# Two residual sequence-mixing blocks followed by a top-k expert layer

A Trainium2 kernel in Tile, and a series of changes to it. Each change is traced through the code, then its result is given.

The kernel keeps 256 tokens of 1024 channels on chip, channels on the partitions, and runs two blocks and then a dense evaluation of the expert layer gated by a top-k choice. The weights of the linear layers stream through `wf` by DMA, are split into a high part `wh` and a low part `wl`, and each of their products is built from three matmuls that accumulate in PSUM. PSUM is shared by two tags of four slots, `b` through `ps` and `d` through `psd`, while `_Slots` hands out named SBUF tags in three size classes. Linear layers and norms are generators, and strings such as `START` interleave their steps in the code. The order in which the code reads and writes tiles sets the dependencies, and a tile that finds its tag full waits until an earlier tile of that tag has had its last access.

## The inputs

The reference program's inputs, by name, type and shape:

~~~text
x: float32 [1, 256, 1024]
c: float32 [1, 1024]
ctx: float32 [1, 256, 1024]
c_ctx: float32 [1024]
w_mod: float32 [1, 1024, 6144]
b_mod: float32 [1, 6144]
norm1_w: float32 [1, 1024]
w_in: float32 [1, 1024, 3584]
ret_decay_f: float32 [1, 8]
ret_decay_b: float32 [1, 8]
w_ret_out: float32 [1, 1024, 1024]
w_four_out: float32 [1, 512, 1024]
w_branch_gate: float32 [1, 1024, 2048]
b_branch_gate: float32 [1, 2048]
w_out: float32 [1, 1024, 1024]
norm2_w: float32 [1, 1024]
w_up: float32 [1, 1024, 5632]
conv_w: float32 [1, 3, 5632]
conv_b: float32 [1, 5632]
w_down: float32 [1, 2816, 1024]
final_norm_w: float32 [1024]
norm1_g_2: float32 [1, 1024]
w_in_2: float32 [1, 1024, 5896]
rw_mu_2: float32 [1, 1792]
rw_w0_2: float32 [1, 512]
rw_w_up_2: float32 [1, 64, 512]
rw_a0_2: float32 [1, 512]
rw_a_up_2: float32 [1, 64, 512]
rw_g_up_2: float32 [1, 128, 512]
rw_k_k_2: float32 [1, 512]
rw_k_a_2: float32 [1, 512]
rw_r_k_2: float32 [1, 8, 64]
rw_gn_w_2: float32 [1, 512]
rw_gn_b_2: float32 [1, 512]
ml_conv_q_w_2: float32 [1, 4, 512]
ml_conv_q_b_2: float32 [1, 512]
ml_conv_k_w_2: float32 [1, 4, 512]
ml_conv_k_b_2: float32 [1, 512]
ml_b_i_2: float32 [1, 4]
ml_b_f_2: float32 [1, 4]
ml_norm_w_2: float32 [1, 512]
gate_b_2: float32 [1, 2048]
p_rw_2: float32 [1, 512, 1024]
p_ml_2: float32 [1, 512, 1024]
w_out_2: float32 [1, 1024, 1024]
norm2_g_2: float32 [1, 1024]
peer_w_q_2: float32 [1, 1024, 2048]
peer_sub_keys_2: float32 [1, 8, 2, 128, 128]
peer_u_2: float32 [1, 16384, 1024]
peer_v_2: float32 [1, 16384, 1024]
final_g_2: float32 [1024]
~~~

## The kernel

This version passes the check below. Parts that the changes do not touch are left out, as marked.

~~~python
import math
from contextlib import ExitStack
import numpy as np
import concourse.bass as bass
import concourse.tile as tile
from concourse import mybir
from concourse._compat import with_exitstack
F32 = mybir.dt.float32
F32R = mybir.dt.float32r
BF16 = mybir.dt.bfloat16
U32 = mybir.dt.uint32
AF = mybir.ActivationFunctionType
ALU = mybir.AluOpType
AX = mybir.AxisListType
PSUM = bass.MemoryType.PSUM
P = 128
T = 256
D = 1024
KT = D // P
NB = T // P
RH = 8
FFN = 2816
NUP = 11
TOPK = 16
PH = 8
START = "ssssmqmfmqmxnlnnn" + "fc" + "hssss" + "qfqfqf"
NUPS = (11, 11, 11, 11)
BESIDE = (("v", 1), ("o", 1), ("q", 1), ("k", 1), ("g0", 2), ("g1", 1), ("g2", 1), ("g3", 1))
EPS = 1e-6
def _blob(parts):
    cols, off, arrs = {}, 0, []
    for name, a in parts:
        a = np.asarray(a, np.float32)
        full = np.zeros((P, int(np.prod(a.shape[1:]))), np.float32)
        full[: a.shape[0]] = a.reshape(a.shape[0], -1)
        cols[name] = (off, a.shape)
        off += full.shape[1]
        arrs.append(full)
    return np.ascontiguousarray(np.concatenate(arrs, axis=1)), cols
def _consts1():
# ... lines 41 to 49 left out
    for m in range(P):
        if m % 64 < 32:
            rot[m + 32, m] = -1.0
        else:
            rot[m - 32, m] = 1.0
    al = 2 * np.pi * np.outer(t, t) / T
# ... lines 56 to 59 left out
    _DFT = np.ascontiguousarray(np.concatenate([dl[:P], dl[P:], dd], axis=1).astype(np.float32))
    c = np.arange(384)[None, :] - 128 - p[:, None]
    return [
        ("rot", rot), ("cos", cos), ("sin", sin),
        ("toepa", np.maximum(c, 0)), ("toepb", np.maximum(-c, 0)),
        ("ip1", np.tile(t + 1, (P, 1))), ("rev", np.tile(T - t, (P, 1))),
    ]
def _consts2():
# ... lines 68 to 88 left out
    return [
# ... lines 90 to 94 left out
        ("reset", np.tile((t % 64 != 0), (P, 1))),
        ("causal", p[:, None] <= p[None, :]),
    ]
def _cols(v):
    return np.asarray(v).reshape(-1, P).T
# ... lines 100 to 112 left out
def _vec2(i):
    g = lambda n: i[n + "_2"][0]
    parts = [
        ("n1g", _cols(g("norm1_g"))), ("mu", _cols(g("rw_mu"))), ("w0", _cols(g("rw_w0"))),
        ("a0", _cols(g("rw_a0"))), ("kk", _cols(g("rw_k_k"))), ("ka", _cols(g("rw_k_a"))),
        ("rk", _cols(g("rw_r_k").reshape(-1))), ("gnw", _cols(g("rw_gn_w"))), ("gnb", _cols(g("rw_gn_b"))),
        ("cqw", np.stack([_cols(g("ml_conv_q_w")[j]) for j in range(4)], axis=1)), ("cqb", _cols(g("ml_conv_q_b"))),
        ("ckw", np.stack([_cols(g("ml_conv_k_w")[j]) for j in range(4)], axis=1)), ("ckb", _cols(g("ml_conv_k_b"))),
        ("mnw", _cols(g("ml_norm_w"))), ("gb", _cols(g("gate_b"))), ("n2g", _cols(g("norm2_g"))),
        ("bi", g("ml_b_i").reshape(4, 1)), ("bf", g("ml_b_f").reshape(4, 1)),
    ]
    return parts
def _chunks(w, width=512):
    k, n = w.shape
    return np.ascontiguousarray(w.reshape(k // P, P, n // width, width).transpose(2, 1, 0, 3))
def _layout(i):
# ... lines 129 to 132 left out
    io = np.ascontiguousarray(np.stack([np.eye(P), np.ones((P, P)), np.ones((P, P)), np.tile(np.arange(P), (P, 1))], axis=1).astype(np.float32))
# ... lines 134 to 157 left out
    return a, (v1c, k1c), v2c
def pulls(work, n):
    def f():
        for _ in range(n):
            next(work, None)
    return f
class _Slots:
    def __init__(self, pool, classes):
        self.pool = pool
        self.classes = sorted(classes)
        self.free_ = {c: [f"s{c}_{i}" for i in range(n)] for c, n in classes}
        self.at = {}
    def __call__(self, shape, name, dt=F32):
        n = int(np.prod(shape[1:])) * 4
        c = next(c for c, _ in self.classes if c >= n)
        tag = self.free_[c].pop(0)
        t = self.pool.tile(shape, dt, tag=tag, name=name)
        self.at[name] = (c, tag)
        return t
    def free(self, *names):
        for n in names:
            c, tag = self.at.pop(n)
            self.free_[c].append(tag)
class _Builder:
    def __init__(self, tc, a, v1c, v2c, out, dbg):
        self.tc, self.nc, self.a, self.out, self.dbg = tc, tc.nc, a, out, dbg
        self.v1c, self.v2c = v1c, v2c
        self.busy = False
        self.ahead = []
    def dump(self, name, ap):
        if self.dbg is not None and name in self.dbg:
            self.nc.sync.dma_start(self.dbg[name], ap)
    def ps(self, name, dt=F32):
        return self.pp.tile([P, 512], dt, tag="b", name=name, bufs=4)
    def psd(self, name):
        return self.pp.tile([P, 512], F32, tag="d", name=name, bufs=4)
    def tmp(self, shape, name, dt=F32):
        n = int(np.prod(shape[1:]))
        tag, bufs = next(x[1:] for x in ((64, "t0", 8), (256, "t1", 6), (512, "t2", 4)) if x[0] >= n)
        return self.tp.tile(shape, dt, tag=tag, name=name, bufs=bufs)
    def split(self, src, h, l):
        self.nc.scalar.copy(h, src)
        self.nc.vector.tensor_sub(l, src, h.bitcast(F32))
    def weights(self, src, n=512, kts=2):
        nc = self.nc
        w = kts * n
        v = lambda t: t[:, :w].rearrange("p (k n) -> p k n", k=kts)
        wf = v(self.wp.tile([P, 1024], F32, tag="wf", name="wf", bufs=4))
        wh = v(self.wp.tile([P, 1024], F32R, tag="wh", name="wh", bufs=3))
        wl = v(self.wp.tile([P, 1024], F32R, tag="wl", name="wl", bufs=3))
        nc.sync.dma_start(wf, src)
        self.split(wf, wh, wl)
        return wh, wl
    def mm_b(self, ps, w, xs, k0, kts, c0, start, stop, n=P):
        nc, (xh, xl), (wh, wl) = self.nc, xs, w
        for k in range(kts):
            s, e = start and k == 0, stop and k == kts - 1
            p, q = wh[:, k, c0:c0 + n], wl[:, k, c0:c0 + n]
            nc.tensor.matmul(ps, p, xh[:, k0 + k, :], start=s, stop=False, skip_group_check=True)
            nc.tensor.matmul(ps, p, xl[:, k0 + k, :], start=False, stop=False, skip_group_check=True)
            nc.tensor.matmul(ps, q, xh[:, k0 + k, :], start=False, stop=e, skip_group_check=True)
    def mm_a(self, ps, w, xs, k0, kts, b, n, start, stop):
        nc, (xh, xl), (wh, wl) = self.nc, xs, w
        for k in range(kts):
            s, e = start and k == 0, stop and k == kts - 1
            x, y = xh[:, k0 + k, b * P:(b + 1) * P], xl[:, k0 + k, b * P:(b + 1) * P]
            nc.tensor.matmul(ps, x, wh[:, k, :n], start=s, stop=False)
            nc.tensor.matmul(ps, x, wl[:, k, :n], start=False, stop=False)
            nc.tensor.matmul(ps, y, wh[:, k, :n], start=False, stop=e)
    def lin(self, src, kts, n, bs=(), as_=(), beside=None):
        for _ in self.lin_units(src, kts, n, bs, as_, beside):
            pass
    def lin_units(self, src, kts, n, bs=(), as_=(), beside=None):
        pb = [[self.psd("psb").rearrange("p (a t) -> p a t", a=2) for _ in range(n // 256)] for _ in bs]
        pa = [[self.psd("psa") for _ in range(NB)] for _ in as_]
        st = min(1024 // n, kts)
        for k0 in range(0, kts, st):
            w = self.ahead.pop(0) if self.ahead else self.weights(src[:, k0:k0 + st], n, st)
            if beside is not None:
                beside()
# ... lines 238 to 244 left out
            yield
        for (_, f), pl in zip(bs, pb):
            for i, ps in enumerate(pl):
                f(ps, 2 * i)
        for (_, f), pl in zip(as_, pa):
            for b, ps in enumerate(pl):
                f(ps[:, :n], b)
    def squares(self, xt, w=None, last=0, warm=False):
        nc = self.nc
        self.pss = self.ps("pss") if self.busy else self.psd("pss")
        for k in range(KT):
            sq = self.tmp([P, T], "sq")
            nc.scalar.activation(sq, xt[:, k], AF.Square, scale=1.0 if w is None else w[:, k:k + 1])
            if k == 0 and warm:
                nc.scalar.activation(self.warm, sq[:, :1], AF.Sqrt)
            if 0 < k <= last:
                nc.vector.tensor_add(sq, sq, acc)
            acc = sq
            if k >= last:
                nc.tensor.matmul(self.pss[:, :T], self.ones, sq, start=k == last, stop=k == KT - 1)
            yield
    def rstd(self, xt, w=None, eps=None, sums=None):
        nc = self.nc
        if sums is None:
            sums = self.squares(xt, w, warm=w is not None)
        for _ in sums:
            pass
        ps = self.pss
        r = self.tmp([P, T], "rstd")
        nc.scalar.activation(r, ps[:, :T], AF.Sqrt, bias=self.eps if eps is None else eps, scale=1.0 / D)
        nc.vector.reciprocal(r, r)
        return r
    def norming(self, xt, r, mul, add, h, l):
        nc = self.nc
        for k in range(KT):
            t = self.tmp([P, T], "nt")
            nc.vector.scalar_tensor_tensor(t, xt[:, k], mul[:, k:k + 1], r, op0=ALU.mult, op1=ALU.mult)
            if add is None:
                self.split(t, h[:, k], l[:, k])
            else:
                s = add[:, k:k + 1]
                nc.scalar.activation(h[:, k], t, AF.Identity, bias=s)
                nc.vector.scalar_tensor_tensor(l[:, k], t, s, h[:, k].bitcast(F32), op0=ALU.add, op1=ALU.subtract)
            yield
    def normed(self, xt, r, mul, add):
        h, l = (self.hp.tile([P, KT, T], F32R, tag=i, name="hx" + i) for i in "hl")
        return (h, l), self.norming(xt, r, mul, add, h, l)
    def blob(self, src, cols, name, tag, width):
        t = self.cp.tile([P, width], F32, tag=tag, name=name)
        self.nc.sync.dma_start(t[:, :src.shape[1]], src)
        def get(n):
            o, shp = cols[n]
            w = int(np.prod(shp[1:]))
            ap = t[:shp[0], o:o + w]
            if len(shp) == 3:
                ap = ap.rearrange("p (a b) -> p a b", a=shp[1])
            return ap
        return get
    def rope(self, dst, scale):
        nc = self.nc
        def consume(ps, n0):
            s = self.tmp([P, 2, T], "rs")
            nc.scalar.activation(s, ps, AF.Copy, scale=scale)
            pr = self.ps("psr").rearrange("p (a t) -> p a t", a=2)
            for i in range(2):
                nc.tensor.matmul(pr[:, i], self.C1("rot"), s[:, i], start=True, stop=True)
            u = self.tmp([P, 2, T], "ru")
            nc.vector.tensor_mul(u, pr, self.C1("sin")[:, None, :].to_broadcast([P, 2, T]))
            d = dst[:, n0:n0 + 2]
            nc.vector.tensor_mul(d, s, self.C1("cos")[:, None, :].to_broadcast([P, 2, T]))
            nc.vector.tensor_add(d, d, u)
        return consume
    def block1(self, xt):
        nc, tc, a, S = self.nc, self.tc, self.a, self.S
        V = self.V1
        xct = S([P, KT, T], "xct")
        ident, ones = self.ident, self.ones
        cp = self.cp
        cs = cp.tile([P, KT, 2], F32, name="cs")
        nc.scalar.activation(cs, V("cv"), AF.Silu)
        mod = cp.tile([P, 48], F32, name="mod")
        modc = cp.tile([P, 16], F32, name="modc")
        def mod_load(j, k0):
            wf = self.wp.tile([P, 1024], F32, tag="wf", name="wf", bufs=4).rearrange("p (k n) -> p k n", k=2)
            nc.sync.dma_start(wf, a["wmod"][j][:, k0:k0 + 2])
            return wf
        csh = cp.tile([P, KT, 2], F32R, name="csh")
        csl = cp.tile([P, KT, 2], F32R, name="csl")
        self.split(cs, csh, csl)
        def mod_first(j):
            ps = self.ps("psm")
            for k0 in range(0, KT, 2):
                wh, wl = self.weights(a["wmod"][j][:, k0:k0 + 2])
                for k in range(2):
                    x, y = csh[:, k0 + k], csl[:, k0 + k]
                    nc.tensor.matmul(ps[:2], x, wh[:, k], start=k0 + k == 0, stop=False)
                    nc.tensor.matmul(ps[:2], x, wl[:, k], start=False, stop=False)
                    nc.tensor.matmul(ps[:2], y, wh[:, k], start=False, stop=k0 + k == KT - 1)
                if k0 + 2 < KT:
                    yield
            row = self.tmp([2, 512], "mrow")
            nc.scalar.copy(row, ps[:2])
            pt = self.ps("pst").rearrange("p (n c) -> p n c", c=2)
            for n in range(4):
                nc.tensor.transpose(pt[:, n, :], row[:, n * P:(n + 1) * P], ident[:2, :2])
            b = V("bmod")[:, 4 * j:4 * j + 4]
            nc.vector.tensor_add(mod[:, 4 * j:4 * j + 4], pt[:, :4, 0], b)
            nc.vector.tensor_add(modc[:, 4 * j:4 * j + 4], pt[:, :4, 1], b)
            yield
        def mod_rest():
            acc = S([P, 512], "macc")
            wf = mod_load(4, 0)
            for j in range(4, 12):
                for k0 in range(0, KT, 2):
                    w = wf
                    if k0 + 2 < KT:
                        wf = mod_load(j, k0 + 2)
                    elif j < 11:
                        wf = mod_load(j + 1, 0)
                    for k in range(2):
                        if k0 + k == 0:
                            nc.vector.tensor_scalar(acc, w[:, k], cs[:, 0, 0:1], None, op0=ALU.mult)
                        else:
                            nc.vector.scalar_tensor_tensor(acc, w[:, k], cs[:, k0 + k, 0:1], acc, op0=ALU.mult, op1=ALU.add)
                    yield
                pt = self.ps("pst")
                for n in range(4):
                    nc.tensor.matmul(pt[:, n:n + 1], acc[:, n * P:(n + 1) * P], ones[:, 0:1], start=True, stop=True)
                nc.vector.tensor_add(mod[:, 4 * j:4 * j + 4], pt[:, :4], V("bmod")[:, 4 * j:4 * j + 4])
            S.free("macc")
            yield
        rest = mod_rest()
        m1 = cp.tile([P, 2, KT], F32, name="m1")
        def scales(j):
            js = slice(4 * j, 4 * j + 4)
            for i, m in enumerate((mod, modc)):
                nc.vector.scalar_tensor_tensor(m1[:, i, js], m[:, 8 + 4 * j:12 + 4 * j], 1.0, V("n1w")[:, js], op0=ALU.add, op1=ALU.mult)
        first = mod_first(0)
        next(first)
        self.consts()
        pulls(first, 3)()
        nc.sync.dma_start(xt, a["xt"])
        first = mod_first(2)
        next(first)
        lgp = cp.tile([P, 2, 4], F32, name="lgp")
        lgr = cp.tile([P, 2, 8], F32, name="lgr")
        for i, (p, d) in enumerate((("dfp", "dfr"), ("dbp", "dbr"))):
            nc.scalar.activation(lgp[:, i], V(p), AF.Exp)
            nc.scalar.activation(lgr[:, i], V(d), AF.Exp)
        nc.vector.tensor_scalar(lgp, lgp, -1.0, None, op0=ALU.mult)
        nc.vector.tensor_scalar(lgr, lgr, -1.0, None, op0=ALU.mult)
        wl = V("wl")
        wctx = cp.tile([P, 2, 2, 8], F32, name="wctx")
# ... lines 398 to 400 left out
        nc.scalar.activation(wctx, wctx, AF.Exp)
        pulls(first, 2)()
        r = self.rstd(xt)
        next(first)
        scales(0)
        hc = tuple(S([P, KT, T], "hc" + i, F32R) for i in "hl")
# ... lines 407 to 409 left out
        def fcopy(ps, b):
            nc.scalar.copy(f[:, b], ps)
        gq = self.lin_units(a["win"][0], KT, 512, bs=[(hx, self.rope(qt, 0.125))])
        gf = self.lin_units(a["win"][6], KT, 512, as_=[(hx, fcopy)])
        second = mod_first(1), mod_first(3)
        work = {"s": soon, "m": second[0], "n": second[1], "q": gq, "f": gf}
        for i in START:
            if i == "x":
                nc.sync.dma_start(xct, a["ct"])
            elif i == "c":
                self.busy = True
                rc = self.rstd(xct)
                self.busy = False
            elif i == "h":
                scales(1)
            elif i == "l":
                self.C1 = C = self.blob(a["con1"], self.v1c[1], "con1", "blob", self.wid)
            else:
                next(work[i], None)
        late = self.norming(xct, rc, m1[:, 1], modc[:, 0:8], *hc)
        kt = S([P, 4, T], "kt")
        kw = S([P, 2, 2, 512], "kw")
        def kctx(ps, b):
            ps = ps.rearrange("p (h d) -> p h d", h=8)
            for i in range(2):
                nc.vector.tensor_mul(kw[:, i, b].rearrange("p (h d) -> p h d", h=8), ps,
                                     wctx[:, i, b, :, None].to_broadcast([P, 8, 64]))
        units = iter(range(1000))
        def beside():
            n = next(units)
            if n < 12 or n % 2 == 0:
                next(rest, None)
        self.lin(a["win"][1], KT, 512, bs=[(hx, self.rope(kt, 1.0))], as_=[(hc, kctx)], beside=pulls(late, 2))
        S.free("xct")
        v = S([P, 2, D], "v")
        vc = S([P, 2, D], "vc")
        for j in range(2):
            def copy_to(dst, j=j):
                def f(ps, b):
                    nc.scalar.copy(dst[:, b, j * 512:(j + 1) * 512], ps)
                return f
            self.lin(a["win"][2 + j], KT, 512, as_=[(hc, copy_to(vc)), (hx, copy_to(v))], beside=beside)
        S.free("hch", "hcl")
        st = S([P, 2, 4, P], "st")
        for i in range(2):
            ps = self.ps("psst").rearrange("p (a e) -> p a e", a=4)
            for h in range(RH):
                for b in range(2):
                    nc.tensor.matmul(ps[64 * (h % 2):64 * (h % 2) + 64, h // 2, :], kw[:, i, b, h * 64:(h + 1) * 64],
                                     vc[:, b, h * P:(h + 1) * P], start=b == 0, stop=b == 1)
            nc.scalar.copy(st[:, i], ps)
        S.free("kw", "vc")
        self.dump("qt", qt)
        self.dump("kt", kt)
        self.dump("st", st)
        stat = cp.tile([P, 2, RH, 2], F32, name="stat")
        o = S([P, 2, D], "o")
        for h in range(RH):
# ... lines 468 to 476 left out
            nc.scalar.activation(e, e, AF.Exp)
            nc.vector.tensor_add(e[:, 128:256], e[:, 128:256], ident)
            ps = self.ps("pssc").rearrange("p (a t) -> p a t", a=2)
            pt = self.tmp([P, 2, T], "pt")
            for j in range(2):
                nc.tensor.matmul(ps[:, j], kt[rows, h // 2, j * P:(j + 1) * P], qt[rows, h // 2, :], start=True, stop=True)
                nc.vector.tensor_mul(pt[:, j], ps[:, j], e[:, 128:384] if j == 0 else e[:, 0:256])
            po = self.ps("pso")
            for b in range(2):
# ... lines 486 to 498 left out
            def silu(ps, b, j=j):
                nc.scalar.activation(gs[:, b, j * 512:(j + 1) * 512], ps, AF.Silu)
# ... lines 501 to 504 left out
            def gates(ps, n0, j=j):
                for i in range(2):
                    n = 4 * j + n0 + i
                    nc.scalar.activation((gr if n < 8 else gf)[:, n % 8], ps[:, i], AF.Sigmoid, bias=V("bbg")[:, n:n + 1])
# ... lines 509 to 511 left out
        dl = self.wp.tile([P, 1024], F32, tag="wf", name="dl", bufs=4)
# ... lines 513 to 528 left out
        rs = cp.tile([P, 2, RH], F32, name="rs8")
# ... lines 530 to 537 left out
        roh, rol = (self.hp.tile([P, KT, T], F32R, tag=i, name="ro" + i) for i in "hl")
# ... lines 539 to 548 left out
        def half():
            yield beside()
            yield beside()
            for _ in range(2):
                for _ in range(2):
                    next(sums)
                yield beside()
        half = pulls(half(), 1)
        for j in range(2):
            def yout(ps, n0, j=j):
                for i in range(2):
                    n = 4 * j + n0 + i
                    nc.vector.scalar_tensor_tensor(xt[:, n], ps[:, i], mod[:, 16 + n:17 + n], xt[:, n], op0=ALU.mult, op1=ALU.add)
# ... lines 562 to 566 left out
        m2 = cp.tile([P, KT], F32, name="m2")
# ... lines 568 to 572 left out
        def down(j, fh, fl):
            for k in range(2):
                w = self.weights(a["wdn"][j][:, k:k + 1], D, 1)
                for n in range(8):
                    self.mm_b(acc[n // 2][:, n % 2], w, (fh[:, k:k + 1], fl[:, k:k + 1]), 0, 1, n * P,
                              j == 0 and k == 0 and n % 2 == 0, j == NUP - 1 and k == 1)
            S.free("fh%d" % j, "fl%d" % j)
# ... lines 580 to 582 left out
            def conv(ps, n0, j=j):
                cv = self.tmp([P, 2, T], "cv")
                for i in range(2):
                    n = (0 if n0 == 0 else 22) + 2 * j + i
                    nc.scalar.activation(cv[:, i], ps[:, i], AF.Identity, bias=cb[:, n:n + 1], scale=cw[:, 1, n:n + 1])
                    nc.vector.scalar_tensor_tensor(cv[:, i, 1:], ps[:, i, :T - 1], cw[:, 0, n:n + 1], cv[:, i, 1:], op0=ALU.mult, op1=ALU.add)
                    nc.vector.scalar_tensor_tensor(cv[:, i, :T - 1], ps[:, i, 1:], cw[:, 2, n:n + 1], cv[:, i, :T - 1], op0=ALU.mult, op1=ALU.add)
                act[n0] = cv
# ... lines 591 to 605 left out
    def merge(self, beside, gr, gf, one, two):
        nc, S = self.nc, self.S
        for j in range(2):
            def first(ps, n0, j=j):
                n = 4 * j + n0
                nc.vector.tensor_mul(gf[:, n:n + 2], ps, gf[:, n:n + 2])
# ... lines 612 to 616 left out
            def second(ps, n0, j=j):
                n = 4 * j + n0
                nc.vector.tensor_mul(gr[:, n:n + 2], ps, gr[:, n:n + 2])
                nc.vector.tensor_add(gr[:, n:n + 2], gr[:, n:n + 2], gf[:, n:n + 2])
                self.split(gr[:, n:n + 2], mh[:, n:n + 2], ml[:, n:n + 2])
            self.lin(one[0][j], one[1], 512, bs=[(x, second)], beside=beside)
        return mh, ml
    def block2(self, xt, C, V):
        nc, tc, a, S = self.nc, self.tc, self.a, self.S
        gp, f = self.cp, self.V1("fnw")
        c = gp.tile([P, KT], F32, name="fc")
        nc.vector.tensor_mul(c, f, f)
        nc.scalar.activation(c, c, AF.Sqrt, bias=self.eps)
        fn = gp.tile([P, KT], F32, name="fn")
# ... lines 631 to 634 left out
        def early():
            for n in ("mq", "mk", "og"):
                pre[n] = S([P, 4, T], n)
            for n in ("gr", "gf"):
                pre[n] = S([P, KT, T], n)
# ... lines 640 to 642 left out
        va = self.va = self.cp.tile([P, 2, 4, P + 1], F32, name="va")
        nc.vector.memset(va[:, :, :, P:], 1.0)
        gr, gf = pre["gr"], pre["gf"]
        def vcopy(ps, b):
            nc.scalar.copy(va[:, b, :, :P], ps.rearrange("p (h d) -> p h d", h=4))
        def osig(ps, n0):
            nc.scalar.activation(pre["og"][:, n0:n0 + 2], ps, AF.Sigmoid)
        def gates(j):
            def f(ps, n0):
                for i in range(2):
                    n = 4 * j + n0 + i
                    nc.scalar.activation((gr if n < 8 else gf)[:, n % 8], ps[:, i], AF.Sigmoid, bias=V("gb")[:, n:n + 1])
            return f
# ... lines 656 to 668 left out
        def last():
            for _ in chain:
                pass
            return self.ym
# ... lines 673 to 676 left out
        def squares():
            s = next(half)
            if s is not None:
                next(s)
                next(s)
        for j in range(2):
            def yout(ps, n0, j=j):
                n = 4 * j + n0
                nc.vector.tensor_add(xt[:, n:n + 2], ps, xt[:, n:n + 2])
# ... lines 686 to 689 left out
    def chain(self, hx, soon, xt, r, C, V):
        yield from self.rwkv(hx, soon, xt, r, C, V)
        yield from self.mlstm(C, V)
    def rwkv(self, hx, soon, xt, r, C, V):
        nc, tc, a, S = self.nc, self.tc, self.a, self.S
        ident, rp = self.ident, self.cp
        omu = rp.tile([P, 14], F32, name="omu")
        nc.vector.tensor_scalar(omu, V("mu"), -1.0, 1.0, op0=ALU.mult, op1=ALU.add)
        def shift(dst, m0):
            def consume(ps, n0):
                for i in range(2):
                    d, m = dst[:, n0 + i], m0 + n0 + i
                    nc.scalar.activation(d, ps[:, i], AF.Copy, scale=omu[:, m:m + 1])
                    nc.vector.scalar_tensor_tensor(d[:, 1:], ps[:, i, :T - 1], V("mu")[:, m:m + 1], d[:, 1:], op0=ALU.mult, op1=ALU.add)
            return consume
# ... lines 705 to 726 left out
        oka = rp.tile([P, 4], F32, name="oka")
        nc.vector.tensor_scalar(oka, V("ka"), -1.0, 1.0, op0=ALU.mult, op1=ALU.add)
        pend = rp.tile([P, 4, 4], F32, name="pend")
        sp = lambda x: x.rearrange("p (b t) -> p b t", b=2)
        for n in range(4):
# ... lines 732 to 756 left out
            yield
        S.free("lw", "at", "kkn", "zr")
        rm = C("rwmask").rearrange("p a t -> p (a t)")
        zs = [self.cp.tile([P, 4, 64], F32, name="zs%d" % i) for i in range(4)]
        nc.vector.memset(zs[0], 0.0)
        yt = S([P, 4, T], "yt")
        for b in range(2):
            bs = slice(b * P, (b + 1) * P)
            tm = {}
            for name, src in (("b", bt), ("k", zk), ("v", zv), ("q", None)):
                d = S([P, 4, P], "tm" + name)
                ps = self.ps("pstm").rearrange("p (a t) -> p a t", a=4)
                for n in range(4):
                    nc.tensor.transpose(ps[:, n], kr[:, n, b, 0] if src is None else src[:, n, bs], ident)
                nc.scalar.copy(d, ps)
                tm[name] = d.rearrange("p n d -> p (n d)")
            yield
            mts = [S([P, 4, 4, P], "mt%d" % i) for i in range(2)]
            mt = lambda h, i: mts[h // 4][:, h % 4, i]
            rt = S([P, RH, P], "rt")
            tt = S([P, RH, P], "tt")
            for h in range(RH):
                rows = slice(64 * (h % 2), 64 * (h % 2) + 64)
                ps = self.ps("psmt")
                rhs = kr[rows, h // 2, b].rearrange("p a t -> p (a t)")
                nc.tensor.matmul(ps[:, :256], bt[rows, h // 2, bs], rhs, start=True, stop=True)
                nc.tensor.matmul(ps[:, 256:], zk[rows, h // 2, bs], rhs, start=True, stop=True)
                nc.vector.tensor_mul(mts[h // 4][:, h % 4].rearrange("p (c a) t -> p c (a t)", c=2), ps.rearrange("p (c a) -> p c a", c=2),
                                     rm[:, None, :].to_broadcast([P, 2, 256]))
                if h % 4 == 3:
                    yield
            idb = ident[:, None, :].to_broadcast([P, 4, P])
            for g in range(2):
                ys = slice(4 * g, 4 * g + 4)
                nc.vector.tensor_mul(rt[:, ys], mts[g][:, :, 0], C("lev1t")[:, None, :].to_broadcast([P, 4, P]))
                nc.vector.tensor_sub(rt[:, ys], idb, rt[:, ys])
                ps = self.ps("pstt").rearrange("p (a t) -> p a t", a=4)
                for y in range(4):
                    nc.tensor.transpose(ps[:, y], rt[:, 4 * g + y], ident)
                nc.scalar.copy(tt[:, ys], ps)
            yield
            for lv in range(1, 6):
                for g in range(2):
                    ys = slice(4 * g, 4 * g + 4)
                    ps = self.ps("psq").rearrange("p (a t) -> p a t", a=4)
                    for y in range(4):
                        nc.tensor.matmul(ps[:, y], mt(4 * g + y, 0), tt[:, 4 * g + y], start=True, stop=True)
                    q = self.tmp([P, 4, P], "q")
                    nc.vector.tensor_mul(q, ps, C("lev")[:, lv - 1, None, :].to_broadcast([P, 4, P]))
                    if lv < 5:
                        p1 = self.ps("psr1").rearrange("p (a t) -> p a t", a=4)
                        for y in range(4):
                            nc.tensor.matmul(p1[:, y], rt[:, 4 * g + y], q[:, y], start=True, stop=True)
                        nc.vector.tensor_sub(tt[:, ys], tt[:, ys], p1)
                    p2 = self.ps("psr2").rearrange("p (a t) -> p a t", a=4)
                    for y in range(4):
                        nc.tensor.matmul(p2[:, y], q[:, y], rt[:, 4 * g + y], start=True, stop=True)
                    nc.vector.tensor_sub(rt[:, ys], rt[:, ys], p2)
                yield
            ktt = S([P, 4, P], "ktt")
            u = S([P, 512], "u")
            uv = S([P, 512], "uv")
            ps = self.ps("psk").rearrange("p (n t) -> p n t", n=4)
            pm = self.ps("psm2")
            for h in range(RH):
                hs = slice(h * 64, (h + 1) * 64)
                nc.tensor.matmul(ps[64 * (h % 2):64 * (h % 2) + 64, h // 2], tm["q"][:, hs], rt[:, h], start=True, stop=True)
                nc.tensor.matmul(pm[:, hs], mt(h, 2), tm["v"][:, hs], start=True, stop=True)
            nc.scalar.copy(ktt, ps)
            nc.scalar.copy(u, pm)
            pu = self.ps("psu")
            for h in range(RH):
                hs = slice(h * 64, (h + 1) * 64)
                nc.tensor.matmul(pu[:, hs], rt[:, h], u[:, hs], start=True, stop=True)
            nc.scalar.activation(uv, pu, AF.Copy, scale=-1.0)
            yield
            for half in range(2):
                ch = 2 * b + half
                tr = slice(64 * half, 64 * half + 64)
                if ch == 0:
                    nc.vector.tensor_copy(u[tr], uv[tr])
                else:
                    split2 = lambda x: x.rearrange("p (n a d) -> p a n d", n=4, a=2)
                    for i in range(2):
# ... lines 841 to 845 left out
                if ch < 3:
                    ps = self.ps("psz2").rearrange("p (n d) -> p n d", n=8)
                    for h in range(RH):
                        rows = slice(64 * (h % 2), 64 * (h % 2) + 64)
                        hs = slice(h * 64, (h + 1) * 64)
                        nc.tensor.matmul(ps[rows, h // 2], tm["k"][tr, hs], tm["v"][tr, hs], start=True, stop=False)
                        nc.tensor.matmul(ps[rows, h // 2], tm["b"][tr, hs], u[tr, hs], start=False, stop=True)
                    z = zs[ch + 1]
                    nc.vector.tensor_add(z, ps[:, :4], zs[ch])
# ... lines 855 to 857 left out
            for h in range(RH):
                rows = slice(64 * (h % 2), 64 * (h % 2) + 64)
                hs = slice(h * 64, (h + 1) * 64)
                n = h // 2
                nc.tensor.matmul(ps[rows, n], tm["v"][:, hs], mt(h, 3), start=True, stop=False)
                nc.tensor.matmul(ps[rows, n], u[:, hs], mt(h, 1), start=False, stop=False)
                for half in range(2):
                    tr = slice(64 * half, 64 * half + 64)
                    nc.tensor.matmul(ps[rows, n, tr], zs[2 * b + half][rows, n], kr[rows, n, b, 1, tr], start=False, stop=half == 1)
            nc.scalar.copy(yt[:, :, bs], ps)
            S.free("tmb", "tmk", "tmv", "tmq", "mt0", "mt1", "rt", "tt", "ktt", "u", "uv")
        S.free("kr", "bt", "zk", "zv")
        yrh = S([P, 4, T], "yrh", F32R)
        yrl = S([P, 4, T], "yrl", F32R)
# ... lines 872 to 892 left out
    def rwkv_first(self, zl, zk, z, C, V):
        nc, a, S = self.nc, self.a, self.S
        lora = self.wp.tile([P, 1024], F32, tag="wf", name="lora", bufs=4)
# ... lines 896 to 922 left out
        nr = self.cp.tile([8, T], F32, name="nr")
# ... lines 924 to 928 left out
    def ml_gates(self, hx, C, V):
# ... lines 930 to 948 left out
        rho = mp.tile([4, T], F32, name="rho")
# ... lines 950 to 952 left out
        gc = mp.tile([P, 2, 2, 4], F32, name="gc")
# ... lines 954 to 975 left out
    def mlstm(self, C, V):
# ... lines 977 to 982 left out
        den = mp.tile([P, 2, 4], F32, name="den")
        vr = mp.tile([P, 2, 4], F32, name="vr")
        stat = mp.tile([P, 2, 4, 2], F32, name="mstat")
# ... lines 986 to 1035 left out
    def residual(self, xt):
        nc = self.nc
        self.acc = [[self.ps("acc") for _ in range(2)] for _ in range(NB)]
        for b in range(NB):
            for k in range(KT):
                nc.tensor.matmul(self.acc[b][k // 4][:, k % 4 * P:(k % 4 + 1) * P], xt[:, k, b * P:(b + 1) * P], self.ident,
                                 start=k % 4 == 0, stop=False, skip_group_check=True)
    def k2(self, shape, name, dt=F32):
        return self.kp.tile(shape, dt, tag="k", name=name, bufs=6)
    def ksm(self, shape, name, dt=F32):
        return self.kp.tile(shape, dt, tag="m", name=name, bufs=8)
# ... lines 1047 to 1049 left out
        def best(v, i, x):
            nc.vector.max(v[:, 0:8], x)
            nc.vector.max_index(i[:, 0:8], v[:, 0:8], x)
            nc.vector.match_replace(x, v[:, 0:8], x, neg)
            nc.vector.max(v[:, 8:16], x)
            nc.vector.max_index(i[:, 8:16], v[:, 8:16], x)
# ... lines 1056 to 1093 left out
    def experts(self, th, tl):
        nc, a, kp = self.nc, self.a, self.kp
        ident, iota = self.ident, self.iota
        W = self.bp.tile([P, P, T], F32, name="W")
        self.pick = [kp.tile([P, 3, PH, TOPK], F32, tag="pick", name="pick%d" % b, bufs=3) for b in range(NB)]
# ... lines 1099 to 1101 left out
        late = []
        def settle(keep=0):
            while len(late) > keep:
                late.pop(0)()
        def put(ps):
            n, t0 = self.n, 4 * self.m
            if t0 < T:
                nc.scalar.activation(W[:, n:n + 2, t0:], ps[:, :, t0:], AF.Gelu)
            if t0:
                g = self.k2([P, 2, T], "g")[:, :, :t0]
                nc.scalar.activation(g, ps[:, :, :t0], AF.Gelu)
                nc.vector.tensor_mul(W[:, n:n + 2, :t0], W[:, n:n + 2, :t0], g)
            self.n += 2
        def up(between=None):
            n = self.un
            self.un += 1
            w = self.weights(a["put"][n], P, KT)
            if between is not None:
                between()
            settle()
            if n % 2 == 0:
                self.ups = self.psd("psu").rearrange("p (a t) -> p a t", a=2)
            ps = self.ups
            self.mm_b(ps[:, n % 2], w, (th, tl), 0, KT, 0, n % 2 == 0, True)
            if n % 2:
                late.append(lambda: put(ps))
        def onehot(m):
            p = pt[4 * m // P]
            ts = slice(4 * m % P, 4 * m % P + 4)
            q1 = self.k2([P, 4, P], "q1")
            q2 = self.k2([P, 4, P], "q2")
            for i in range(4):
                t = 4 * m % P + i
                nc.vector.tensor_scalar(q1[:, i], iota, p[:, 0, t:t + 1], p[:, 2, t:t + 1], op0=ALU.is_equal, op1=ALU.mult)
            nc.vector.tensor_tensor(q2, iota[:, None, :].to_broadcast([P, 4, P]), p[:, 1, ts, None].to_broadcast([P, 4, P]), op=ALU.is_equal)
            return q1, q2
        def gates(q1, q2):
            ps = self.psd("psg").rearrange("p (a t) -> p a t", a=4)
            for i in range(4):
                nc.tensor.matmul(ps[:, i], q2[:, i], q1[:, i], start=True, stop=True)
            def put():
                n, t0 = self.n, 4 * self.m
                v = W[:, :, t0:t0 + 4].rearrange("p i t -> p t i")
                if n:
                    nc.vector.tensor_mul(v[:, :, :n], ps[:, :, :n], v[:, :, :n])
                if n < P:
                    nc.scalar.copy(v[:, :, n:], ps[:, :, n:])
                self.m += 1
            return put
        todo = []
        def beside():
            while todo:
                if next(todo[0], 0) is None:
                    return
                todo.pop(0)
        for j in range(4):
            def cq(ps, n0):
                nc.scalar.copy(q[n0 // 2], ps)
            q = [self.k2([P, 2, T], "pq") for _ in range(2)]
            self.lin(a["wq"][j], KT, 512, bs=[((th, tl), cq)], beside=beside)
            while todo:
                beside()
            sk = self.wp.tile([P, 1024], F32, tag="wf", name="sk", bufs=4)[:, :512].rearrange("p (a t) -> p a t", a=4)
            nc.sync.dma_start(sk, a["skt"][:, 4 * j:4 * j + 4])
            for b in range(NB):
                ps = self.psd("psco").rearrange("p (a t) -> p a t", a=4)
                for i in range(4):
                    nc.tensor.matmul(ps[:, i], q[i // 2][:, i % 2, b * P:(b + 1) * P], sk[:, i], start=True, stop=True)
                s = self.k2([P, 4, P], "s")
                nc.scalar.copy(s, ps)
                todo.append(self.topk(s, b, j))
            for i in range(NUPS[j]):
                up(beside if i % 4 != 3 else None)
        while todo:
            up(beside)
        pt = []
        for b in range(NB):
            ps = self.psd("pspt").rearrange("p (a t) -> p a t", a=4)
            for i in range(3):
                nc.tensor.transpose(ps[:, i], self.pick[b][:, i].rearrange("p h k -> p (h k)"), ident)
            pt.append(kp.tile([P, 3, P], F32, tag="pick", name="pickt%d" % b, bufs=3))
            nc.scalar.copy(pt[b], ps[:, :3])
        G = T // 4
        left = P - self.un
        q = onehot(0)
        for m in range(G):
            def step(m=m):
                nonlocal q
                r, q = q, onehot(m + 1) if m + 1 < G else None
                settle()
                late.append(gates(*r))
            for i in range((m + 1) * left // G - m * left // G):
                up(step if i == 0 else None)
        settle()
        acc = self.acc
        ws = []
        def out(n, b, w, wv):
            (wh, wl), (vh, vl) = w, wv
            x, y = (z[:, n % 2, b * P:(b + 1) * P] for z in (wh, wl))
            for c in range(2):
                cs = slice(c * 512, (c + 1) * 512)
                nc.tensor.matmul(acc[b][c], x, vh[:, 0, cs], start=False, stop=False, skip_group_check=True)
                nc.tensor.matmul(acc[b][c], x, vl[:, 0, cs], start=False, stop=False, skip_group_check=True)
                nc.tensor.matmul(acc[b][c], y, vh[:, 0, cs], start=False, stop=n == P - 1, skip_group_check=True)
        for n in range(P):
            if n % 2 == 0:
                w = tuple(self.k2([P, 2, T], i, F32R) for i in ("wwh", "wwl"))
                self.split(W[:, n:n + 2], *w)
            ws.append((n, w, self.weights(a["pv"][n][:, None], D, 1)))
            if n < P - 3:
                n, w, wv = ws.pop()
                for b in range(NB):
                    out(n, b, w, wv)
        fg = self.wp.tile([P, 1024], F32, tag="wf", name="fg", bufs=4)
        nc.sync.dma_start(fg, a["fg"].to_broadcast([P, D]))
        for b in range(NB):
            for n, w, wv in ws:
                out(n, b, w, wv)
            ss = self.ksm([P, 2], "ss")
            o = [self.k2([P, 512], "o") for _ in range(2)]
            for c in range(2):
                cs = slice(c * 512, (c + 1) * 512)
                nc.scalar.activation(o[c], acc[b][c], AF.Square, accum_out=ss[:, c:c + 1])
                if b == 0 and c == 0:
                    nc.scalar.activation(self.warm, ss[:, :1], AF.Sqrt)
# ... lines 1227 to 1230 left out
            for c in range(2):
                cs = slice(c * 512, (c + 1) * 512)
                nc.vector.scalar_tensor_tensor(o[c], acc[b][c], r, fg[:, cs], op0=ALU.mult, op1=ALU.mult)
                nc.sync.dma_start(self.out[0, b * P:(b + 1) * P, cs], o[c])
@with_exitstack
def tile_blocks(ctx, tc, a, v1c, v2c, out, dbg=None):
    nc = tc.nc
    k = _Builder(tc, a, v1c, v2c, out, dbg)
    gp = k.gp = ctx.enter_context(tc.tile_pool(name="g", bufs=1))
    k.hp = ctx.enter_context(tc.tile_pool(name="h", bufs=1))
    k.wp = ctx.enter_context(tc.tile_pool(name="wp", bufs=1))
    k.pp = ctx.enter_context(tc.tile_pool(name="pp", bufs=1, space=PSUM))
    for n, v in (("eps", EPS), ("eps_gn", 64e-5), ("eps_ml", 1e-5), ("eps2", EPS * EPS)):
        t = gp.tile([P, 1], F32, name=n)
        nc.vector.memset(t, v)
        setattr(k, n, t)
    io = gp.tile([P, 4, P], F32, name="io")
    k.consts = lambda: nc.sync.dma_start(io, a["io"])
    k.ident, k.ones, k.onesrow = io[:, 0], io[:, 1], io[:, 1:3].rearrange("p a t -> p (a t)")
    k.iota = io[:, 3]
    k.warm = gp.tile([P, 1], F32, name="warm")
    with ExitStack() as c0:
        k.cp = c0.enter_context(tc.tile_pool(name="cb", bufs=1))
        k.S = _Slots(c0.enter_context(tc.tile_pool(name="s", bufs=1)), [(2048, 7), (4096, 12), (8192, 6)])
        k.tp = c0.enter_context(tc.tile_pool(name="t", bufs=1))
# ... lines 1256 to 1260 left out
        C = V = k.blob(a["cv2"], v2c, "cv2", "blob", wid)
# ... lines 1262 to 1265 left out
        for i in range(3):
            k.ahead.append(k.weights(a["wq"][0][:, 2 * i:2 * i + 2]))
            pulls(work, 2 if i < 2 else KT)()
    with ExitStack() as c1:
        k.bp = c1.enter_context(tc.tile_pool(name="w", bufs=1))
        k.kp = c1.enter_context(tc.tile_pool(name="k", bufs=1))
        k.experts(th, tl)
def kernel(**inputs):
    import concourse.bacc as _bacc
    from concourse.bass_utils import run_bass_kernel_spmd as _run
    nc = _bacc.Bacc("TRN2", target_bir_lowering=False, num_devices=1)
    arrays, v1c, v2c = _layout(inputs)
    aps = {n: nc.dram_tensor(f"in_{n}_dram", v.shape, mybir.dt.from_np(v.dtype), kind="ExternalInput").ap()
           for n, v in arrays.items()}
    out = nc.dram_tensor("out_0_dram", (1, T, D), F32, kind="ExternalOutput").ap()
    with tile.TileContext(nc) as tc:
        tile_blocks(tc, aps, v1c, v2c, out)
    r = _run(nc, [{f"in_{n}_dram": v for n, v in arrays.items()}], core_ids=[0])
    return r.results[0]["out_0_dram"]
~~~

## The check

Each version is built for the chip and then run in the instruction-level simulator with its race detector on. The run must end, and the outputs must be finite and agree with the reference within bounds. A version can fail by a data race (a PSUM bank conflict among them), a semaphore race, a deadlock, NaN or inf, wrong values, a read of memory that it has not written, or a refusal by the build. The simulator fills memory that was never written with NaN and refuses most reads of bytes that still belong to an earlier tile. Tile gives a tile its slot at its first write; tiles of one tag take their slots in the order in which the code first writes them, while other ready work may be reordered; a deadlock over slots is found when the kernel is built.

## Change 1, to the kernel above

~~~diff
--- before.py
+++ after.py
@@ -182,7 +182,6 @@
     def __init__(self, tc, a, v1c, v2c, out, dbg):
         self.tc, self.nc, self.a, self.out, self.dbg = tc, tc.nc, a, out, dbg
         self.v1c, self.v2c = v1c, v2c
-        self.busy = False
         self.ahead = []
     def dump(self, name, ap):
         if self.dbg is not None and name in self.dbg:
@@ -251,7 +250,7 @@
                 f(ps[:, :n], b)
     def squares(self, xt, w=None, last=0, warm=False):
         nc = self.nc
-        self.pss = self.ps("pss") if self.busy else self.psd("pss")
+        self.pss = self.psd("pss")
         for k in range(KT):
             sq = self.tmp([P, T], "sq")
             nc.scalar.activation(sq, xt[:, k], AF.Square, scale=1.0 if w is None else w[:, k:k + 1])
@@ -417,9 +416,7 @@
             if i == "x":
                 nc.sync.dma_start(xct, a["ct"])
             elif i == "c":
-                self.busy = True
                 rc = self.rstd(xct)
-                self.busy = False
             elif i == "h":
                 scales(1)
             elif i == "l":
~~~

The change deletes the `busy` flag with all three of its assignments, so `squares` always takes `pss` from tag `d` through `psd`, including in `rstd(xct)` at the `c` of `START`. Two things are to be checked: whether tag `d` can give `pss` a slot while `gq` and `gf` are part-way through, and whether every other call of `squares` keeps the tag it had.

At `c`, `START` has advanced `gq` twice and `gf` twice. `gq` has two `psb` tiles open (`n // 256` is 2) and `gf` two `psa` tiles (`NB` is 2), which is all four slots of tag `d`. Their last readers, `rope`'s `consume` and `fcopy`, run on each generator's fifth advance, after the units for `k0` 4 and 6. Those units need `hx` columns 4 to 7, which the second `ssss` writes through `norming`.

`norming` takes `nt` from tag `t1`, six slots. The `r` of `rstd(xt)` keeps one until the eighth `s`. With `last=0` each `sq` is released by its own matmul into `pss`, so `sq` for `k` 0 to 4 fill the other five. `sq` for `k` 5 waits, and the later `nt` tiles queue behind it. `pss` waits for `psb` and `psa`, these for `hx`, `hx` for `nt`, and `nt` for the matmuls into `pss`. The circle is closed.

With `busy` False, `squares` already chose `psd`, so calls such as `rstd(xt)` keep tag `d`. Only the call at `c` moves, and it deadlocks.

Verdict: it deadlocks.

Result: the version deadlocked.

~~~text
DeadlockException: Deadlock detected!
Tile pss_502 (needed by I-505, InstMatmult from kernel.py::263) is waiting for a slot of tag 'd' of pool 'pp' (bufs=4); all of that tag's slots are held by psa_340, psa_341, psb_296, psb_297.
Tile sq_518 (needed by I-519, InstActivation from kernel.py::256) is waiting for a slot of tag 't1' of pool 't' (bufs=6); all of that tag's slots are held by rstd_235, sq_503, sq_506, sq_509, sq_512, sq_515.
Tile wh_627 (needed by I-630, InstTensorCopy from kernel.py::198) is waiting for a slot of tag 'wh' (without tag= or offset=, a tile's tag is its name) of pool 'wp' (bufs=3); all of that tag's slots are held by wh_549, wh_579, wh_597.
[cut]
~~~

## Change 2, to the kernel above

~~~diff
--- before.py
+++ after.py
@@ -251,7 +251,7 @@
                 f(ps[:, :n], b)
     def squares(self, xt, w=None, last=0, warm=False):
         nc = self.nc
-        self.pss = self.ps("pss") if self.busy else self.psd("pss")
+        self.pss = self.psd("pss")
         for k in range(KT):
             sq = self.tmp([P, T], "sq")
             nc.scalar.activation(sq, xt[:, k], AF.Square, scale=1.0 if w is None else w[:, k:k + 1])
~~~

The change makes `squares` allocate `pss` with `psd` in every call, while the assignments to `self.busy` around `rstd(xct)` stay in place. Two things are to be checked: whether nothing else that is needed still depends on `self.busy`, and whether one of the four `d` slots can come free for `pss` given the `psb` and `psa` tiles that `gq` and `gf` have open.

`self.busy` is set in `__init__` and around `rc = self.rstd(xct)`, and the expression that chose between `ps` and `psd` was in `squares`. With that expression gone the assignments are plain Python that emits no instruction. Calls made with the flag False took `psd` before and still do; the call at `c` moves from tag `b` to tag `d`.

By `c`, `gq` and `gf` have each run the units for `k0` 0 and 2. Two `psb` and two `psa` tiles fill tag `d`, and each is read last by its consumer, after the units for `k0` 4 and 6. Those units multiply `hx` columns 4 to 7, written by the four `s` steps after `h`.

Each of those steps needs an `nt` tile from tag `t1`. Of its six slots, `r` from `rstd(xt)` holds one until `norming` ends, and `sq` for `k` 0 to 4 hold five, because the matmuls that read them write `pss`, which has no slot. `sq` for `k` 5 waits and every later `nt` is ordered behind it. So no `hx` column arrives, no `d` slot is freed, and the build deadlocks.

Verdict: it deadlocks.

Result: the version deadlocked.

~~~text
DeadlockException: Deadlock detected!
Tile pss_502 (needed by I-505, InstMatmult from kernel.py::264) is waiting for a slot of tag 'd' of pool 'pp' (bufs=4); all of that tag's slots are held by psa_340, psa_341, psb_296, psb_297.
Tile sq_518 (needed by I-519, InstActivation from kernel.py::257) is waiting for a slot of tag 't1' of pool 't' (bufs=6); all of that tag's slots are held by rstd_235, sq_503, sq_506, sq_509, sq_512, sq_515.
Tile wh_627 (needed by I-630, InstTensorCopy from kernel.py::199) is waiting for a slot of tag 'wh' (without tag= or offset=, a tile's tag is its name) of pool 'wp' (bufs=3); all of that tag's slots are held by wh_549, wh_579, wh_597.
[cut]
~~~

## Change 3, to the kernel above

~~~diff
--- before.py
+++ after.py
@@ -23,7 +23,7 @@
 NUP = 11
 TOPK = 16
 PH = 8
-START = "ssssmqmfmqmxnlnnn" + "fc" + "hssss" + "qfqfqf"
+START = "ssssmqmfmqmxnlnnn" + "fcf" + "hssss" + "qfqfqf"
 NUPS = (11, 11, 11, 11)
 BESIDE = (("v", 1), ("o", 1), ("q", 1), ("k", 1), ("g0", 2), ("g1", 1), ("g2", 1), ("g3", 1))
 EPS = 1e-6
~~~

The change adds one `f` to `START` after `c`, so `gf` is advanced a third time before the `h` step and the second run of `s` steps. Two things are to be checked: whether the columns of `hx` that this advance of `gf` multiplies have been written by `soon` by then, and whether `gf` still runs `fcopy` exactly once over its complete sums.

`soon` writes one column of `hx` per `s`, since `norming` yields once for each `k`. The letters before `c` contain four `s`, so columns 0 to 3 are written. `gf` takes two columns per unit, because `st` is `min(1024 // 512, 8)`, which is 2. Its advance before `c` that follows `nnn` is the second, with `k0` 2 and columns 2 and 3. The added `f` is the third, with `k0` 4 and columns 4 and 5.

In `mm_a` that unit reads `xh[:, k0 + k, b * P:(b + 1) * P]` as the stationary operand, so its first matmul reads column 4 of the high tile `hxh`. The write of column 4 is the fifth `s`, which stands after `h`. A dependency follows the order of the code, so the later write waits for this read and nothing makes the read wait for the write.

`gf` is now advanced six times. It has four units, `fcopy` runs on the fifth advance after all of them, and the sixth gets the default of `next(work[i], None)`. `fcopy` runs once for each `b`, but over sums that include unwritten columns. The matmul reads memory never written.

Verdict: it reads memory that it has not written, or goes out of bounds.

Result: the version read memory that it had not written, or went out of bounds.

~~~text
RuntimeError: Attempt to read data for sbuf tensor hxh_263 (id: 61) accessed memory that's uninitialized
~~~
